# A change to a kernel

A Trainium2 kernel in Tile. Each change is traced through the code before it is run; then its result is given, and at the end why.

## The inputs

From the reference program:

~~~python
D_MODEL = 1024
BATCH = 1
SEQ = 256
DEPTH = 1
CHUNK = 64
GMLP_BLOCK = 128
GMLP_GROUPS = 4
GMLP_WIDTH = D_MODEL
GMLP_GROUP_DIM = GMLP_WIDTH // GMLP_GROUPS
SB_HEADS = 16
SB_HEAD_DIM = 64
SB_WIDTH = SB_HEADS * SB_HEAD_DIM
SB_QBLOCK = 128
D_FF = 2816
N_BRANCHES = 2
D_IN = 2 * GMLP_WIDTH + 3 * SB_WIDTH + N_BRANCHES * D_MODEL
EPS = 1e-6
DEPTH_2 = 2
N_HEADS = 16
HEAD_DIM = D_MODEL // N_HEADS
D_FF_2 = 4 * D_MODEL
N_A_LAYERS = DEPTH_2 // 2
N_B_LAYERS = DEPTH_2 - N_A_LAYERS
MOBA_BLOCK = 256
MOBA_TOPK = 3
MOBA_Q_CHUNK = 16
FOX_Q_BLOCK = 128
RMS_EPS = 1e-6
NEG_INF = -1e30
_drawn_inputs = setup_inputs
def setup_inputs(seed=0):
    out = dict(first_inputs(seed))
    for name, value in second_inputs(seed + 1).items():
        if name != "x":
            out[name + "_2"] = value
    return out
def setup_inputs(seed=0):
    import zlib
    import numpy as np
    out = dict(_drawn_inputs(seed))
    spreads = {}
    factors = {'b_gate': 5.164,
     'gmlp_ln_g': 4.17,
     'gmlp_ln_b': 3.738,
     'ff2_norm': 2.975,
     'attn_norm_2': 8.0,
     'kv_norm_2': 8.0,
     'mlp_norm_2': 3.553,
     'final_norm_2': 2.854}
    for name, (base, spread) in spreads.items():
        noise = np.random.default_rng([zlib.crc32(name.encode()), seed]).standard_normal(out[name].shape)
        drawn = base * np.exp(spread * noise) if base else spread * noise
        out[name] = __import__('jax').numpy.asarray(drawn.astype(out[name].dtype))
    for name, factor in factors.items():
        out[name] = (out[name] * factor).astype(out[name].dtype)
    return out
~~~

## The kernel

This version passes the check below. Parts that the changes do not touch are left out, as marked.

~~~python
from contextlib import ExitStack
import concourse.bass as bass
import concourse.tile as tile
from concourse import mybir
from concourse._compat import with_exitstack
F32 = mybir.dt.float32
F32R = mybir.dt.float32r
BF = mybir.dt.bfloat16
I32 = mybir.dt.int32
AF = mybir.ActivationFunctionType
OP = mybir.AluOpType
AX = mybir.AxisListType
D = 1024
T = 256
DFF = 2816
DFF2 = 4096
EPS = 1e-6
NEG = -1e30
RAW = 6
HI = 5
LO = 4
class Group:
    def __init__(self, ring, srcs, ktiles, xin, tok=False, stagger=0, wide=False):
        self.ring, self.srcs, self.ktiles, self.xin = ring, srcs, ktiles, xin
        self.tok, self.stagger, self.wide = tok, stagger, wide
        self.width = sum(c for _, _, c in srcs)
        self.banks = self.width // (128 if wide else 256)
        self.kph = 1024 // self.width
        self.ps = None
# ... lines 30 to 38 left out
):
    nc = tc.nc
    V, S, PE = nc.vector, nc.scalar, nc.tensor
    consts = ctx.enter_context(tc.tile_pool(name="consts", bufs=1))
    raws = ctx.enter_context(tc.tile_pool(name="raws", bufs=RAW))
    whis = ctx.enter_context(tc.tile_pool(name="whis", bufs=HI))
    wlos = ctx.enter_context(tc.tile_pool(name="wlos", bufs=LO))
    big = ctx.enter_context(tc.tile_pool(name="big", bufs=1))
    tmps = ctx.enter_context(tc.tile_pool(name="tmps", bufs=9))
    smalls = ctx.enter_context(tc.tile_pool(name="smalls", bufs=4))
    psum = ctx.enter_context(tc.tile_pool(name="psum", bufs=4, space=bass.MemoryType.PSUM))
    ctx.enter_context(tc.manual_schedule())
    def slot(i, shape, dt=F32, name="slot"):
        return big.tile(shape, dt, name=f"{name}{i}", tag=f"s{i}")
    def temp(dt=F32, name="tmp"):
        return tmps.tile([128, 768], dt, name=name, tag="tmp")
    def bank(ring):
        return psum.tile([128, 512], F32, name=f"ps{ring}", tag=f"ps{ring}")
    def flip(ring):
        return {"A": "B", "B": "A"}[ring]
    def both(ap):
        return ap.rearrange("p a t -> p (a t)")
    def raw32(ap):
        return ap.bitcast(F32)
    def v2(ap):
        return ap.rearrange("p (a b) -> p a b", a=2)
    def bc2(ap):
        return ap[:, None, :].to_broadcast([128, 2, T])
    halves, units, events, before, between = [], [], {}, {}, {}
    def at(u, fn, *a):
        events.setdefault(int(u), []).append((fn, a))
    def pre(u, fn, *a):
        before.setdefault(int(u), []).append((fn, a))
    def mid(u, fn, *a):
        between.setdefault(int(u), []).append((fn, a))
    def add(g):
        g.u0 = len(units)
        hs = []
        for k0 in range(0, g.ktiles, g.kph):
            hs.append(len(halves))
            halves.append((g, k0))
        n = len(hs) - g.stagger
        units.extend((g, [h]) for h in hs[:n])
        if g.stagger:
            units.append((g, hs[n:]))
        g.u1 = len(units) - 1
        return g
    raw_t, hi_t, lo_t = {}, {}, {}
    state = {"hi": 0, "lo": 0, "dma": 0}
    def issue_dma():
        h = state["dma"]
        if h >= len(halves):
            return
        state["dma"] += 1
        g, k0 = halves[h]
        t = raws.tile([128, g.kph, g.width], F32, name="raw", tag="raw")
        raw_t[h] = t
        off = 0
        for ap, c0, cols in g.srcs:
            ld = ap.shape[1]
            nc.sync.dma_start(
                t[:, :, off:off + cols],
                bass.AP(tensor=ap.tensor, offset=ap.offset + k0 * 128 * ld + c0,
                        ap=[[ld, 128], [128 * ld, g.kph], [1, cols]]))
            off += cols
    def split_hi(n):
        while state["hi"] <= min(n, len(halves) - 1):
            h = state["hi"]
            state["hi"] += 1
            hi_t[h] = whis.tile([128, 1024], F32R, name="whi", tag="whi")
            S.activation(hi_t[h], raw_t[h].rearrange("p k c -> p (k c)"), AF.Copy)
    def split_lo(n):
        while state["lo"] <= min(n, len(halves) - 1):
            h = state["lo"]
            state["lo"] += 1
            lo_t[h] = wlos.tile([128, 1024], F32R, name="wlo", tag="wlo")
            V.tensor_sub(lo_t[h], raw_t.pop(h).rearrange("p k c -> p (k c)"), raw32(hi_t[h]))
            issue_dma()
    def unit_mm(u):
        g, hs = units[u]
        if g.ps is None:
            g.ps = [bank(g.ring) for _ in range(g.banks)]
            g.started = [False] * g.banks
        seq = [(h, kl) for h in hs for kl in range(g.kph)]
        def mm(b, dst, lhsT, rhs, stop):
            PE.matmul(dst, lhsT, rhs, start=not g.started[b], stop=stop, skip_group_check=True)
            g.started[b] = True
        def ws(h, kl, b, parts=(0, 1, 2)):
            k = halves[h][1] + kl
            last = k == g.ktiles - 1
            if g.wide:
                col = kl * g.width + b * 128
                wh, wl = hi_t[h][:, col:col + 128], lo_t[h][:, col:col + 128]
                x = g.xin(k, b)
                if len(parts) == 3:
                    mm(b, g.ps[b][:, :T], wl, x[:, 0, :], False)
                    mm(b, g.ps[b], wh, both(x), last)
                for i in parts if len(parts) == 1 else ():
                    mm(b, g.ps[b][:, T:] if i == 1 else g.ps[b][:, :T], wl if i == 2 else wh,
                       x[:, int(i == 1), :], False)
                return
            for j in range(2):
                nt = 2 * b + j
                col = kl * g.width + nt * 128
                wh, wl = hi_t[h][:, col:col + 128], lo_t[h][:, col:col + 128]
                x = g.xin(k, nt)
                dst = g.ps[b][:, j * T:(j + 1) * T]
                for i in parts:
                    mm(b, dst, wl if i == 2 else wh, x[:, int(i == 1), :], last and j == 1 and i == 2)
        def tsm(h, kl, tok, chs):
            k = halves[h][1] + kl
            last = k == g.ktiles - 1
            nch = g.width // 512
            xh, xl = (g.xin(k, 0)[:, i, tok * 128:(tok + 1) * 128] for i in range(2))
            for ch in chs:
                col = kl * g.width + ch * 512
                b = tok * nch + ch
                mm(b, g.ps[b], xh, hi_t[h][:, col:col + 512], False)
                mm(b, g.ps[b], xh, lo_t[h][:, col:col + 512], False)
            for ch in chs:
                col = kl * g.width + ch * 512
                b = tok * nch + ch
                mm(b, g.ps[b], xl, hi_t[h][:, col:col + 512], last)
        if g.tok:
            nch = g.width // 512
            if len(hs) > 1:
                for b in range(g.banks):
                    for h, kl in seq:
                        tsm(h, kl, b // nch, (b % nch,))
            else:
                for h, kl in seq:
                    for tok in range(2):
                        tsm(h, kl, tok, range(nch))
        elif len(hs) > 1:
            for b in range(g.banks):
                for h, kl in seq:
                    ws(h, kl, b)
        elif u < 2:
            for b in range(g.banks):
                for i in range(3):
                    for h, kl in seq:
                        ws(h, kl, b, (i,))
        else:
            for h, kl in seq:
                for b in range(g.banks):
                    ws(h, kl, b)
    gains0 = tmps.tile([128, 768], F32, name="gains0", tag="tmp")
    V.memset(gains0[:, :128], 0.0)
    jp = consts.tile([128, 128], I32)
    nc.gpsimd.iota(jp, pattern=[[1, 128]], base=0, channel_multiplier=-1)
    ident = consts.tile([128, 128], F32)
    V.tensor_scalar(ident, jp, 0.0, None, op0=OP.is_equal)
    x_in = slot(0, [128, 2, D], name="xin")
    gains = consts.tile([128, 128], F32)
    V.memset(gains, 0.0)
    def rows(ap, r, n, dst=gains):
        nc.sync.dma_start(dst[r:r + n, :128], bass.AP(tensor=ap.tensor, offset=ap.offset, ap=[[128, n], [1, 128]]))
    def load_x(c0, cols):
        for t in range(2):
            nc.sync.dma_start(
                x_in[:, t, c0:c0 + cols],
                bass.AP(tensor=x.tensor, offset=x.offset + t * 128 * D + c0, ap=[[D, 128], [1, cols]]))
    load_x(0, 256)
    rows(ff1_norm, 0, 8, gains0)
    G_FF1, G_MIX, G_FF2, G_FIN, G_AT, G_KV, G_MLP, G_BG = 0, 8, 16, 24, 32, 48, 56, 72
    bs_bc = consts.tile([128, 4, 128], F32)
    w_s = consts.tile([128, 4, 128], F32)
    wf_raw = consts.tile([128, 8, 16], F32)
    bf_col = consts.tile([16, 1], F32)
    def load_consts():
        rows(mix_norm, G_MIX, 8)
        rows(ff2_norm, G_FF2, 8)
        rows(final_norm, G_FIN, 8)
        rows(attn_norm_2, G_AT, 16)
        rows(kv_norm_2, G_KV, 8)
        rows(mlp_norm_2, G_MLP, 16)
        rows(b_gate, G_BG, 16)
        for dst, ap, pat in (
                (w_s, gmlp_w_s, [[128, 128], [128 * 128, 4], [1, 128]]),
                (bs_bc, gmlp_b_s, [[0, 128], [128, 4], [1, 128]]),
                (wf_raw, w_f_2, [[16, 128], [128 * 16, 8], [1, 16]]),
                (bf_col, b_f_2, [[1, 16], [1, 1]])):
            nc.sync.dma_start(dst, bass.AP(tensor=ap.tensor, offset=ap.offset, ap=pat))
    gcol = consts.tile([128, 128], F32)
    gfa = consts.tile([128, 8], F32)
    ones = consts.tile([128, 128], F32)
    V.memset(ones, 1.0)
    eps = consts.tile([128, 1], F32)
    V.memset(eps, EPS)
    one = ones[:, 0:1]
    eps2 = consts.tile([128, 1], F32)
    V.memset(eps2, EPS * EPS)
    xT = consts.tile([128, 8, T], F32)
    identb = consts.tile([128, 128], BF)
    maskS = consts.tile([128, 2, 128], BF)
    maskF = consts.tile([128, 256], BF)
    tri = consts.tile([128, 128], F32R)
    nones = consts.tile([128, 128], F32R)
    dist = consts.tile([128, 384], F32)
    maskA = consts.tile([128, 384], F32)
    wmT = consts.tile([128, 4, 128], F32)
    def late_consts():
        V.tensor_copy(identb, ident)
        for j in range(2):
            V.tensor_scalar(maskS[:, j, :], jp, 0.0, NEG, op0=OP.is_le, op1=OP.mult)
            V.tensor_scalar(maskF[:, j * 128:(j + 1) * 128], jp, 0.0, NEG, op0=OP.is_gt, op1=OP.mult)
        V.tensor_scalar(tri, jp, 0.0, -1.0, op0=OP.is_le, op1=OP.mult)
        V.tensor_scalar(nones, ones, -1.0, None, op0=OP.mult)
        V.tensor_scalar(dist[:, 256:384], jp, -1.0, None, op0=OP.mult)
        V.tensor_copy(dist[:, 128:256], dist[:, 256:384])
        V.tensor_scalar(dist[:, 0:128], dist[:, 256:384], 128.0, None, op0=OP.add)
        V.memset(maskA[:, 0:128], 0.0)
        V.tensor_scalar(maskA[:, 128:256], jp, 0.0, NEG, op0=OP.is_gt, op1=OP.mult)
        V.tensor_scalar(maskA[:, 256:384], jp, 0.0, NEG, op0=OP.is_gt, op1=OP.mult)
    def w_s_prep(ring):
        p = bank(ring)
        for g in range(4):
            PE.transpose(p[:, g * 128:(g + 1) * 128], w_s[:, g, :], ident)
        V.tensor_copy(wmT, p.rearrange("p (g t) -> p g t", g=4))
        V.memset(wmT[64:128, :, 0:64], 0.0)
    def hn_tile():
        return [big.tile([128, 8, 2, T], F32R, name="hn", tag="hn")]
    def part(ts, k, i, n=1):
        per = 8 // len(ts) if len(ts) == 1 else 4
        v = ts[k // per][:, k % per:k % per + n, i, :]
        return v if n > 1 else v[:, 0, :]
    def xpair(ts, k):
        per = 8 // len(ts) if len(ts) == 1 else 4
        return ts[k // per][:, k % per]
    def split(hi, lo, src):
        S.activation(hi, src, AF.Copy)
        V.tensor_sub(lo, src, raw32(hi))
    def second(g, p, name="gs"):
        t = v2(temp(name=name)[:, :512])
        for j in range(2):
            S.activation(t[:, j, :], g.ps[2 * p + j][:, T:], AF.Copy)
        return t
    def first(g, p, t):
        for j in range(2):
            V.tensor_add(t[:, j, :], g.ps[2 * p + j][:, :T], t[:, j, :])
    def splits(n0, outs, i):
        for k in (n0, n0 + 1):
            for ts, cols in outs:
                if i == 0:
                    S.activation(part(ts, k, 0), xT[:, k, :], AF.Copy, scale=cols[:, k:k + 1])
                else:
                    V.scalar_tensor_tensor(part(ts, k, 1), xT[:, k, :], cols[:, k:k + 1], raw32(part(ts, k, 0)),
                                           op0=OP.mult, op1=OP.subtract)
    def resid(g, b, alpha, outs):
        xb = xT[:, 2 * b:2 * b + 2, :]
        V.scalar_tensor_tensor(xb, v2(g.ps[b]), alpha, xb, op0=OP.mult, op1=OP.add)
        splits(2 * b, outs, 0)
        splits(2 * b, outs, 1)
    def resid_wide(u, g, p, n0, alpha, outs):
        t = second(g, p, "rs")
        xb = xT[:, n0:n0 + 2, :]
        def add_on():
            V.scalar_tensor_tensor(xb, t, alpha, xb, op0=OP.mult, op1=OP.add)
            for j in range(2):
                V.scalar_tensor_tensor(xb[:, j, :], g.ps[2 * p + j][:, :T], alpha, xb[:, j, :],
                                       op0=OP.mult, op1=OP.add)
        pre(u + 1, add_on)
        mid(u + 1, splits, n0, outs, 0)
        pre(u + 2, splits, n0, outs, 1)
    R = {}
    def squares(half, cols=None):
        sq = []
        for b in (2 * half, 2 * half + 1):
            t = temp(name="sq")
            if cols is None:
                S.activation(v2(t[:, :512]), xT[:, 2 * b:2 * b + 2, :], AF.Square)
            else:
                for j in range(2):
                    k = 2 * b + j
                    S.activation(t[:, j * T:(j + 1) * T], xT[:, k, :], AF.Square, scale=cols[:, k:k + 1])
            sq.append(t[:, :512])
        return sq
    def norm_at(u, ring, two=False, cols=False, u0=None, fring=None):
        n = 512 if two else T
        gains_of = (None, gcol[:, G_FIN:G_FIN + 8]) if two else (None,)
        def a0():
            R.clear()
            R["acc"] = smalls.tile([128, 2, T], F32, name="acc", tag="acc", bufs=1)
            R["half"] = []
            for c in gains_of:
                sq = squares(0, c)
                V.tensor_add(sq[0], sq[0], sq[1])
                R["half"].append(sq[0])
        def a1():
            R["sq"] = [squares(1, c) for c in gains_of]
        def b():
            for i, (h, sq) in enumerate(zip(R["half"], R["sq"])):
                V.tensor_add(sq[0], sq[0], sq[1])
                V.tensor_add(h, h, sq[0])
                V.tensor_add(R["acc"][:, i, :], h[:, :T], h[:, T:])
        def c():
            p = bank(ring)
            R["p"] = p
            PE.matmul(p[:, :n], ones, both(R["acc"])[:, :n], start=True, stop=True)
            r = smalls.tile([128, T], F32, name="rstd", tag="rstd", bufs=2)
            S.activation(r, p[:, :T], AF.Sqrt, bias=eps, scale=1.0 / D)
            R["r"] = r
        def d():
            r = R["r"]
            V.reciprocal(r, r)
            if not two:
                e(r)
        def d2():
            r = smalls.tile([128, T], F32, name="rstd2", tag="rstd", bufs=2)
            S.activation(r, R["p"][:, :T], AF.Copy, scale=EPS)
            V.tensor_add(r, r, R["p"][:, T:2 * T])
            S.activation(r, r, AF.Sqrt, bias=eps2, scale=1.0 / D)
            V.reciprocal(r, r)
            e(r)
        def d3(ks):
            for k in ks:
                V.scalar_tensor_tensor(xT[:, k, :], xT[:, k, :], gcol[:, G_FIN + k:G_FIN + k + 1], R["r"],
                                       op0=OP.mult, op1=OP.mult)
        def e(r):
            R["bc"] = r
            if cols:
                rq = smalls.tile([128, T], F32, name="rq", tag="rq", bufs=1)
                V.tensor_scalar(rq, r, 0.125, None, op0=OP.mult)
                R["q"] = rq
        def f():
            r = R["bc"]
            p = bank(fring or ring)
            for t in range(2):
                PE.transpose(p[:, t * 128:(t + 1) * 128], r[:, t * 128:(t + 1) * 128], ident)
            rc = smalls.tile([128, 2], F32, name="rcol", tag="rcol", bufs=2)
            V.tensor_copy(rc, p[:, :T].rearrange("p (t c) -> p t c", t=2)[:, :, 0])
            R["col"] = rc
        pre(u + 1 if u0 is None else u0, a0)
        pre(u + 2, a1)
        mid(u + 2, b)
        v = u + 4 if two else u + 3
        at(v, c)
        if two:
            pre(v + 1, d2)
            pre(v + 4, d)
            for i in range(4):
                pre(v + 5 + i, d3, (2 * i, 2 * i + 1))
        else:
            pre(v + 1, d)
        if cols:
            at(v + 3, f)
    def colsof(base, i=0):
        return gcol[:, base + 8 * i:base + 8 * i + 8]
    A, B = "A", "B"
    cur = {}
    def hn_in(k, nt):
        return xpair(cur["hn"], k)
    def fixed_in(name):
        def f(k, nt):
            ts = cur[name]
            assert (id(ts), k) in ready, (name, k)
            return xpair(ts, k)
        return f
    ready = set()
    def hidden(name, slots):
        def mk():
            cur[name] = [slot(i, [128, 4, 2, T], F32R, name=name) for i in slots]
        return mk
    def put_hidden(u, name, nt, src):
        ts = cur[name]
        def lo():
            V.tensor_sub(part(ts, nt, 1, 2), src, raw32(part(ts, nt, 0, 2)))
            ready.update((id(ts), nt + j) for j in range(2))
        S.activation(part(ts, nt, 0, 2), src, AF.Copy)
        pre(u + 1, lo)
    def ffn(ring, name, wg, wu, wd, slots):
        r, lead = ring, None
        for i in range(DFF // 256):
            g = add(Group(r, [(wg, 256 * i, 256), (wu, 256 * i, 256)], 8, hn_in, wide=True))
            if lead is None:
                lead = g
                at(g.u0, hidden(name, slots))
                norm_at(g.u0, flip(r), u0=None if g.u0 else 2)
            def gate2(g=g):
                g.gate = second(g, 0, "gt")
            def gate1(g=g):
                first(g, 0, g.gate)
                V.tensor_mul(g.gate, g.gate, bc2(R["bc"]))
            def gate0(g=g):
                S.activation(g.gate, g.gate, AF.Silu)
                g.up = second(g, 1, "ut")
            def up1(g=g):
                first(g, 1, g.up)
                V.tensor_mul(g.up, g.up, bc2(R["bc"]))
                V.tensor_mul(g.up, g.up, g.gate)
            def up0(g=g, i=i):
                put_hidden(g.ev + 2, name, 2 * i, g.up)
            g.ev = max(g.u1, lead.u0 + 4)
            at(g.ev, gate2)
            pre(g.ev + 1, gate1)
            mid(g.ev + 1, gate0)
            pre(g.ev + 2, up1)
            mid(g.ev + 2, up0)
            r = flip(r)
        return down(r, wd, DFF // 128, fixed_in(name))
    def down(r, w, ktiles, xin, stagger=2):
        return [add(Group((r, flip(r))[i], [(w, 512 * i, 512)], ktiles, xin, stagger=i * stagger, wide=True))
                for i in range(2)]
    g1, u1, d1 = ff1_w_gate[0], ff1_w_up[0], ff1_w_down[0]
    ff1 = ffn(A, "ffa", g1, u1, d1, (1, 2, 3, 4, 5, 6))
    def resid_to(gs, alpha, bases, second=(8, 2)):
        outs = []
        def mk():
            cur["hn"] = hn_tile()
            outs.append((cur["hn"], bases[0]()))
        def mk2():
            if len(bases) > 1:
                cur["hn2"] = [slot(i, [128, 4, 2, T], F32R, name="kv") for i in second]
                outs.append((cur["hn2"], bases[1]()))
        at(gs[0].u1, mk)
        at(gs[0].u1, mk2)
        for i in range(4):
            if len(gs) > 1:
                g, p = gs[i // 2], i % 2
                u = g.u1 + p * (1 if g.stagger else 2)
                at(u, lambda u=u, g=g, p=p, i=i: resid_wide(u, g, p, 2 * i, alpha, outs))
            else:
                at(gs[0].u1 + i // 2, lambda i=i: resid(gs[0], i, alpha, outs))
    resid_to(ff1, 0.5, [lambda: colsof(G_MIX)])
    win = w_in[0]
    r = flip(ff1[1].ring)
    gates = []
    for i in range(4):
        gates.append(add(Group(r, [(win, 5120 + i * 512, 512)], 8, hn_in, wide=True)))
        r = flip(r)
    norm_at(gates[0].u0, flip(gates[0].ring), cols=True, fring=gates[0].ring)
    at(gates[0].u0 + 1, late_consts)
    at(gates[0].u0 + 1, w_s_prep, flip(gates[0].ring))
    lnp = {}
    def ln_load():
        lnp["t"] = slot(2, [128, 2, D], name="lnp")
        for i, ap in enumerate((gmlp_ln_g, gmlp_ln_b)):
            S.dma_start(lnp["t"][:, i, :], bass.AP(tensor=ap.tensor, offset=ap.offset, ap=[[0, 128], [1, D]]))
    at(gates[0].u0 + 3, ln_load)
    def gate_evac(u, g, q, p):
        i, nt = q // 2, 4 * (q % 2) + 2 * p
        if nt == 0:
            cur["gate", i] = slot((0, 7)[i], [128, 8, T], name="gate")
        t = second(g, p, "gl")
        def g1():
            first(g, p, t)
            V.tensor_mul(t, t, bc2(R["bc"]))
        def g0():
            for j in range(2):
                S.activation(cur["gate", i][:, nt + j, :], t[:, j, :], AF.Sigmoid,
                             bias=gcol[:, G_BG + 8 * i + nt + j:G_BG + 8 * i + nt + j + 1])
        pre(u + 1, g1)
        mid(u + 1, g0)
    for q, g in enumerate(gates):
        for p in range(2):
            u = max(g.u1, gates[0].u0 + 4) + p
            at(u, gate_evac, u, g, q, p)
    gv = add(Group(r, [(win, D, D)], 8, hn_in, tok=True))
    gu = []
    for i in range(2):
        r = flip(r)
        gu.append(add(Group(r, [(win, 512 * i, 512)], 8, hn_in, wide=True)))
    def gv_evac(b):
        if b == 0:
            cur["gv"] = slot(8, [128, 2, D], name="gv")
        t, ch = divmod(b, 2)
        S.activation(cur["gv"][:, t, ch * 512:(ch + 1) * 512], gv.ps[b], AF.Gelu, scale=R["col"][:, t:t + 1])
    def gu_evac(u, b):
        if b == 0:
            cur["u"] = slot(1, [128, 8, T], name="u")
        t = second(gu[b // 2], b % 2, "ul")
        def g1():
            first(gu[b // 2], b % 2, t)
            V.tensor_mul(t, t, bc2(R["bc"]))
        pre(u + 1, g1)
        mid(u + 1, S.activation, cur["u"][:, 2 * b:2 * b + 2, :], t, AF.Gelu)
    def ln_stats():
        mv = smalls.tile([128, 8, 2], F32, name="mv", tag="mv", bufs=1)
        for i in range(8):
            t, g = divmod(i, 4)
            st = smalls.tile([128, 6], F32, name="st", tag="st", bufs=4)
            V.bn_stats(st, cur["gv"][:, t, g * 256:(g + 1) * 256])
            V.bn_aggr(mv[:, i, :], st)
        rs = smalls.tile([128, 8], F32, name="lnr", tag="lnr", bufs=1)
        S.activation(rs, mv[:, :, 1], AF.Sqrt, bias=eps, scale=1.0)
        V.reciprocal(rs, rs)
        lnp["mv"], lnp["rs"] = mv, rs
    def ln_apply(hf, t):
        for g in (2 * hf, 2 * hf + 1):
            i = 4 * t + g
            xg = cur["gv"][:, t, g * 256:(g + 1) * 256]
            V.tensor_scalar(xg, xg, lnp["mv"][:, i, 0:1], lnp["rs"][:, i:i + 1],
                            op0=OP.subtract, op1=OP.mult)
        c = slice(hf * 512, (hf + 1) * 512)
        xt = cur["gv"][:, t, c]
        V.tensor_mul(xt, xt, lnp["t"][:, 0, c])
        V.tensor_add(xt, xt, lnp["t"][:, 1, c])
    SP = r
    def spatial_pe(b):
        p = cur["sp", b] = bank(SP)
        for j in range(2):
            ct = 2 * b + j
            for n in range(2):
                PE.matmul(p[:, (2 * j + n) * 128:(2 * j + n + 1) * 128],
                          cur["gv"][:, n, ct * 128:(ct + 1) * 128], wmT[:, b, :], start=True, stop=True)
    def spatial_evac(u, b):
        if b == 0:
            cur["ya"] = [slot(i, [128, 4, 2, T], F32R, name="ya") for i in (3, 4)]
        t = temp(name="sm")
        V.tensor_add(t[:, :512].rearrange("p (a b) -> p a b", a=4),
                     cur["sp", b].rearrange("p (a b) -> p a b", a=4),
                     bs_bc[:, b, None, :].to_broadcast([128, 4, 128]))
        V.tensor_mul(v2(t[:, :512]), v2(t[:, :512]), cur["u"][:, 2 * b:2 * b + 2, :])
        yh, yl = (part(cur["ya"], 2 * b, i, 2) for i in range(2))
        S.activation(yh, v2(t[:, :512]), AF.Copy)
        mid(u, V.tensor_sub, yl, v2(t[:, :512]), raw32(yh))
# ... lines 555 to 572 left out
        def b():
            for i in range(2):
                V.tensor_sub(qk[:, 2 * i + 1], ts[i], raw32(qk[:, 2 * i]))
            cur["qk", gi] = qk
        pre(u + 1, b)
    def v_evac(g, ch, s):
        if ch == 0:
            cur["v"] = slot(s, [128, 2, D], name="v")
        for t in range(2):
            S.activation(cur["v"][:, t, ch * 512:(ch + 1) * 512], g.ps[t], AF.Copy, scale=R["col"][:, t:t + 1])
    def qkv_groups(ring, wq, q0, wk, k0, wv, v0, kin, slots, vslot, wait=0):
        def xin(k, nt):
            return hn_in(k, nt) if nt < 2 else kin(k, nt)
        qs = []
        def qk(gi):
            g = add(Group(ring, [(wq, q0 + 256 * gi, 256), (wk, k0 + 256 * gi, 256)], 8, xin))
            g.ev = max(g.u1, qs[0].u0 + wait + gi if qs else g.u0 + wait)
            at(g.ev, qk_evac, g.ev, g, gi, slots)
            qs.append(g)
        def vg(ch):
            g = add(Group(ring, [(wv, v0 + 512 * ch, 512)], 8, kin, tok=True))
            at(g.u1, v_evac, g, ch, vslot)
            vs.append(g)
        vs = []
        qk(0)
        qk(1)
        vg(0)
        qk(2)
        vg(1)
        qk(3)
        return qs, vs
    def pair_units(qs, vs, step, lag, first=1):
        us = []
        for p in range(8):
            u = max(qs[p // 2].ev + 1, vs[p // 4].u1 + 1 - lag, qs[0].u0 + first)
            if us:
                u = max(u, us[-1] + step)
            us.append(u)
        return us
    def qk_of(p):
        qk = cur["qk", p // 2]
        return [qk[:, i, p % 2, :] for i in range(4)]
    def pv(u, p, w, O, name):
# ... lines 616 to 625 left out
        S.activation(part(ts, p, 0), O[:, 0:256], AF.Copy)
        def lo():
            V.tensor_sub(part(ts, p, 1), O[:, 0:256], raw32(part(ts, p, 0)))
            ready.add((id(ts), p))
        pre(u + 1, lo)
    def scores(banks, c, n, left, right, cl, cr, start):
        for i, j in ((0, 0), (0, 1), (1, 0)):
            for h in range(2):
                rw = slice(64 * h, 64 * h + 64)
                PE.matmul(banks[h][:, c:c + n], left[i][rw, cl:cl + 128], right[j][rw, cr:cr + n],
                          start=start and i + j == 0, stop=i == 1, skip_group_check=True)
    sb = {}
    def stick_1(ring, p):
        qh, ql, kh, kl = qk_of(p)
        hb = [bank(ring), bank(ring)]
        sb[p] = hb
        scores(hb, 0, 256, (kh, kl), (qh, ql), 0, 0, True)
        scores(hb, 256, 128, (kh, kl), (qh, ql), 128, 128, False)
        a = temp(name="za")
        for h in range(2):
            PE.matmul(v2(hb[h])[:, :, 0:128], identb, maskS, start=False, stop=True, skip_group_check=True)
            V.tensor_scalar(a[:, h * 384:h * 384 + 384], hb[h][:, :384], 30.0, None, op0=OP.min)
        sb[p, "a"] = a
    def stick_2(p):
        a = sb[p, "a"]
        S.activation(a, a, AF.Exp)
        S.activation(a, a, AF.Ln, bias=one)
    def stick_2b(p):
        hb = sb[p]
        a = sb[p, "a"]
        for h in range(2):
            ah = a[:, h * 384:h * 384 + 384]
            V.tensor_max(ah, hb[h][:, :384], ah)
        h, l = temp(F32R, name="sph"), temp(F32R, name="spl")
        S.activation(h, a, AF.Copy)
        sb[p, "s"] = (h, l)
    def stick_2c(p):
        h, l = sb[p, "s"]
        V.tensor_sub(l, sb[p, "a"], raw32(h))
# ... lines 665 to 676 left out
    def stick_4(u, p):
        pv(u, p, sb[p, "w"], sb[p][0], "yb")
    QR = flip(SP)
# ... lines 680 to 693 left out
    def brA_evac(g, i, b):
        n0 = 4 * i + 2 * b
        ga = cur["gate", 0][:, n0:n0 + 2, :]
        V.tensor_mul(ga, ga, v2(g.ps[b]))
    for i, g in enumerate(brA):
        for b in range(2):
            at(g.u1, brA_evac, g, i, b)
    def brB_evac(banks):
        if banks[0] == 0:
            cur["mg"] = [slot(i, [128, 4, 2, T], F32R, name="mg") for i in (3, 4)]
        ts = []
        mg = cur["mg"]
        def lo(i):
            b = banks[i]
            V.tensor_sub(part(mg, 2 * b, 1, 2), ts[i], raw32(part(mg, 2 * b, 0, 2)))
            ready.update((id(mg), 2 * b + j) for j in range(2))
# ... lines 710 to 722 left out
    ff2 = ffn(flip(wout[1].ring), "ffb", ff2_w_gate[0], ff2_w_up[0], ff2_w_down[0], (5, 6, 7, 8, 0, 1))
    resid_to(ff2, 0.5, [lambda: gfa])
    def soft_1(ring, p, terms, ct=None):
        qh, ql, kh, kl = qk_of(p)
# ... lines 727 to 731 left out
        mx = smalls.tile([128, 2, 2], F32, name="mx", tag="mx", bufs=3)
# ... lines 733 to 746 left out
    def soft_2(p):
        s, mx = sb[p, "s"]
        sm = smalls.tile([128, 4], F32, name="sm", tag="smx", bufs=3)
        V.memset(sm, 0.0)
        cols = ((0, 256), (256, 384), (384, 640), (640, 768))
        for i, (a, b) in enumerate(cols):
            S.activation(s[:, a:b], s[:, a:b], AF.Exp, bias=mx[:, i:i + 1], accum_out=sm[:, i:i + 1])
        sb[p, "m"] = sm
    def soft_2b(p):
        s, sm = sb[p, "s"][0], sb[p, "m"]
        V.reciprocal(sm, sm)
        for i, (a, b) in enumerate(((0, 256), (256, 384), (384, 640), (640, 768))):
            V.tensor_scalar(s[:, a:b], s[:, a:b], sm[:, i:i + 1], None, op0=OP.mult)
# ... lines 760 to 771 left out
    def soft_4(u, p, name):
        pv(u, p, sb[p, "w"], sb[p][0], name)
    slopes = [2.0 ** (-8.0 * (i + 1) / 16) for i in range(16)]
    def moba_bias(h):
        if h % 5 == 0 and h < 15:
            cur["bias", h // 5] = slot(2 + h // 5, [128, 5, 384], name="bias")
        if h < 15:
            bt = cur["bias", h // 5][:, h % 5, :]
        else:
            bt = cur["bias", 3] = consts.tile([128, 384], F32, name="bias15")
        V.scalar_tensor_tensor(bt, dist, -slopes[h], maskA, op0=OP.mult, op1=OP.add)
    def moba_terms(h):
        bt = cur["bias", h // 5][:, h % 5, :] if h < 15 else cur["bias", 3]
        return bt[:, :256], bt[:, 256:]
    def fox_terms(h):
        ncb = cur["ncb"][h // 8][:, h % 8, :]
        return ncb, ncb[:, :128]
    def soft_attention(qs, vs, ring, name, terms, first, ct=None):
        for p, u in enumerate(pair_units(qs, vs, 2, 2, first)):
            at(u, soft_1, ring, p, terms, ct)
            at(u, soft_2, p)
            (at if any(g.ev == u + 1 for g in qs) else mid)(u + 1, soft_2b, p)
            at(u + 2, soft_3, p)
            at(u + 3, soft_4, u + 3, p, name)
    def mlp(ring, name, w, slots):
        r, lead = ring, None
        for i in range(8):
            g = add(Group(r, [(w, 512 * i, 512)], 8, hn_in, wide=True))
            if i == 0:
                at(g.u0, hidden(name, slots))
                norm_at(g.u0, flip(r))
            def evac(u, g, i, p):
                t = second(g, p, "rl")
                def e1():
                    first(g, p, t)
                    V.scalar_tensor_tensor(t, t, 0.0, bc2(R["bc"]), op0=OP.max, op1=OP.mult)
                def e0():
                    S.activation(t, t, AF.Square)
                    put_hidden(u + 1, name, 4 * i + 2 * p, t)
                pre(u + 1, e1)
                mid(u + 1, e0)
            lead = g if i == 0 else lead
            for p in range(2):
                u = max(g.u1, lead.u0 + 4) + p
                at(u, evac, u, g, i, p)
            r = flip(r)
        return r
    for h in range(16):
        at(ff2[0].u0 - 43 + h, moba_bias, h)
    wqkv = moba_w_qkv_2[0]
    r = flip(ff2[1].ring)
    qs, vs = qkv_groups(r, wqkv, 0, wqkv, D, wqkv, 2 * D, hn_in, (1, 7), 0, wait=7)
    norm_at(qs[0].u0, flip(r), two=True, cols=True)
    at(qs[0].u1, hidden("oa", (8, 5)))
    wo = add(Group(r, [(w_o_2[0], 0, D)], 8, fixed_in("oa"), stagger=2))
    soft_attention(qs, vs, flip(r), "oa", moba_terms, 8)
    resid_to([wo], 1.0, [lambda: colsof(G_MLP)])
    r = mlp(flip(r), "ma", w_up_2[0], (2, 3, 4, 0, 1, 6, 7, 5))
    dn = down(r, w_down_2[0], 32, fixed_in("ma"))
    resid_to(dn, 1.0, [lambda: colsof(G_AT, 1), lambda: colsof(G_KV)])
    def kv_in(k, nt):
        return xpair(cur["hn2"], k)
    FR = flip(dn[1].ring)
    FP = flip(FR)
    qs, vs = qkv_groups(FR, fox_w_q_2[0], 0, w_kv_2, 0, w_kv_2, D, kv_in, (0, 1), 6, wait=5)
    norm_at(qs[0].u0, FP, cols=True)
    fx = {}
    def fox_f0():
        fx["wf"] = wf = slot(7, [128, 2, 8, 128], F32R, name="wf")
        nc.gpsimd.memset(raw32(wf), 0.0)
        split(wf[:, 0, :, 0:16], wf[:, 1, :, 0:16], wf_raw)
        fx["sel"] = sel = slot(3, [128, 16, 128], F32R, name="sel")
        V.tensor_copy(sel, ident[:, 0:16, None].to_broadcast([128, 16, 128]))
    def fox_f1():
        wf = fx["wf"]
        p = bank(FP)
        for k in range(8):
            h, l = (kv_in(k, 0)[:, i, :] for i in range(2))
            PE.matmul(p[:, :T], wf[:, 0, k, :], h, start=k == 0, stop=False, skip_group_check=True)
            PE.matmul(p[:, :T], wf[:, 0, k, :], l, start=False, stop=False, skip_group_check=True)
            PE.matmul(p[:, :T], wf[:, 1, k, :], h, start=False, stop=k == 7, skip_group_check=True)
        fx["p"] = p
    def fox_f2():
        fv, av = temp(name="f")[:16, :T], temp(name="fa")[:16, :T]
        V.tensor_mul(fv, fx["p"][:16, :T], R["bc"][:16, :])
        V.tensor_scalar(fv, fv, bf_col[:, 0:1], None, op0=OP.add)
        V.tensor_scalar(av, fv, -30.0, None, op0=OP.max)
        S.activation(av, av, AF.Exp, scale=-1.0)
        S.activation(av, av, AF.Ln, bias=one[:16])
        fx["f"] = fv, av
        fx["cpad"] = cpad = temp(name="cpad")
        nc.gpsimd.memset(cpad[:, :512], 0.0)
    def fox_f3():
        fv, av = fx["f"]
        cpad = fx["cpad"]
        V.scalar_tensor_tensor(fv, av, -1.0, fv, op0=OP.mult, op1=OP.min)
        V.tensor_tensor_scan(cpad[:16, :T], one[:16].to_broadcast([16, T]), fv, 0.0, OP.mult, OP.add)
        V.tensor_scalar(cpad[:16, T:512], cpad[:16, :T], -1.0, None, op0=OP.mult)
        ch, cl = temp(F32R, name="cph"), temp(F32R, name="cpl")
        split(ch[:, :T], cl[:, :T], cpad[:, T:512])
        fx["cc"] = (fx["sel"], ch, cl)
    def fox_f3b():
        cpad = fx["cpad"]
        p = bank(FP)
        for t in range(2):
            PE.transpose(p[:, t * 128:(t + 1) * 128], cpad[:, t * 128:(t + 1) * 128], ident)
        ct = smalls.tile([128, 2, 16], F32, name="ct", tag="ct", bufs=1)
        for t in range(2):
            V.tensor_copy(ct[:, 1 - t, :], p[:, t * 128:t * 128 + 16])
        cur["ct"] = ct
        cur["ncb"] = [slot(4, [128, 8, T], name="ncb"), slot(5, [128, 8, T], name="ncb")]
    def fox_f4(j):
        sel, ch, cl = fx["cc"]
        for b in range(2 * j, 2 * j + 2):
            p = bank(FP)
            for i in range(2):
                h = 2 * b + i
                for c, s in enumerate((ch, cl)):
                    PE.matmul(p[:, i * T:(i + 1) * T], sel[:, h, :], s[:, :T], start=c == 0, stop=c == 1,
                              skip_group_check=True)
            dst = cur["ncb"][b // 4][:, 2 * b % 8:2 * b % 8 + 2, :]
            S.activation(dst, v2(p), AF.Copy)
# ... lines 894 to 907 left out
    last = add(Group(r, [(w_down_2[1], 0, D)], 32, fixed_in("mb"), tok=True, stagger=4))
    fin = {}
    def x_back():
        fin["x"] = slot(2, [128, 2, D], name="xtok")
        gs = big.tile([128, 2, D], F32, name="fings", tag="hn")
# ... lines 913 to 922 left out
    def finish():
        sss, rs, ys = [], [], {}
        for t in range(2):
            sss.append(smalls.tile([128, 3], F32, name="ss", tag="ss", bufs=2))
            rs.append(smalls.tile([128, 1], F32, name="fr", tag="fr", bufs=2))
            V.memset(sss[t], 0.0)
        def add(t, hf, n=1):
            w = 512 // n
            for i in range(n):
                c = hf * 512 + i * w
                xh = fin["x"][:, t, c:c + w]
                V.tensor_add(xh, xh, last.ps[2 * t + hf][:, i * w:(i + 1) * w])
                S.activation(fin["sq"][:, c:c + w], xh, AF.Square, accum_out=sss[t][:, hf + i:hf + i + 1])
        def gain(t, hf):
            y = ys[t, hf] = temp(name="yo")[:, :512]
            V.tensor_mul(y, fin["x"][:, t, hf * 512:(hf + 1) * 512], fin["g"][:, hf * 512:(hf + 1) * 512])
        def norm(t):
            V.reduce_sum(rs[t], sss[t], axis=AX.X)
            S.activation(rs[t], rs[t], AF.Sqrt, bias=eps, scale=1.0 / D)
        def store(t):
            V.reciprocal(rs[t], rs[t])
            V.tensor_scalar(ys[t, 0], ys[t, 0], rs[t], None, op0=OP.mult)
            if t:
                S.activation(ys[t, 1], ys[t, 1], AF.Copy, scale=rs[t])
            else:
                V.tensor_scalar(ys[t, 1], ys[t, 1], rs[t], None, op0=OP.mult)
            for hf in range(2):
                (S if t and hf else nc.sync).dma_start(
                    bass.AP(tensor=out.tensor, offset=out.offset + t * 128 * D + hf * 512,
                            ap=[[D, 128], [1, 512]]), ys[t, hf])
        add(0, 0)
        gain(0, 0)
        add(0, 1)
        gain(0, 1)
        norm(0)
        store(0)
        add(1, 0)
        gain(1, 0)
        add(1, 1, 2)
        gain(1, 1)
        norm(1)
        store(1)
    at(last.u1 - 3, S.preload_act_table, AF.Sqrt)
    at(last.u1, finish)
    issue_dma()
    load_x(256, 256)
    issue_dma()
    load_x(512, 512)
    for _ in range(RAW - 2):
        issue_dma()
    S.preload_act_table(AF.Copy)
    p = bank(A)
    warm = bank(A)
    def warm_up(n):
        for _ in range(n):
            PE.transpose(warm[:, :128], ident, ident)
    cur["hn"] = hn_tile()
    xps = {}
    def first_half():
        g = halves[0][0]
        state["hi"] = state["lo"] = 1
        wh, wl = whis.tile([128, 1024], F32R, name="whi", tag="whi"), wlos.tile([128, 1024], F32R, name="wlo", tag="wlo")
        hi_t[0], lo_t[0] = wh, wl
        wh, wl = (t.rearrange("p (k c) -> p k c", c=g.width) for t in (wh, wl))
        w = raw_t.pop(0)
        parts = [slice(i * 128, i * 128 + 128) for i in range(g.banks)]
        return ([lambda c=c: S.activation(wh[:, :, c], w[:, :, c], AF.Copy) for c in parts],
                [lambda c=c: V.tensor_sub(wl[:, :, c], w[:, :, c], raw32(wh[:, :, c])) for c in parts])
    def x_turn(b):
        xps[b] = bank(B)
        for t in range(2):
            for j in range(2):
                k = 2 * b + j
                PE.transpose(xps[b][:, j * T + t * 128:j * T + (t + 1) * 128],
                             x_in[:, t, k * 128:(k + 1) * 128], ident)
    def x_bank(b, whi=(), wlo=()):
        if b not in xps:
            x_turn(b)
        p = xps[b]
        for j in range(2):
            S.activation(part(cur["hn"], 2 * b + j, 0), p[:, j * T:(j + 1) * T], AF.Copy,
                         scale=gcol[:, 2 * b + j:2 * b + j + 1])
        for fn in whi:
            fn()
        for j in range(2):
            k = 2 * b + j
            V.scalar_tensor_tensor(part(cur["hn"], k, 1), p[:, j * T:(j + 1) * T], gcol[:, k:k + 1],
                                   raw32(part(cur["hn"], k, 0)), op0=OP.mult, op1=OP.subtract)
        for fn in wlo:
            fn()
    warm_up(10)
    x_turn(0)
    PE.transpose(p[:, :128], gains0[:, :128], ident)
    V.tensor_copy(gcol[:, 0:8], p[:, 0:8])
    warm_up(6)
    x_bank(0, *first_half())
    issue_dma()
    x_bank(1)
    warm_up(6)
    def x_keep():
        for b in range(4):
            if b % 2:
                V.tensor_copy(xT[:, 2 * b:2 * b + 2, :], v2(xps[b]))
            else:
                S.activation(xT[:, 2 * b:2 * b + 2, :], v2(xps[b]), AF.Copy)
    for i, fn in ((1, x_keep), (1, lambda: x_bank(3)), (0, lambda: x_bank(2))):
        events.setdefault(i, []).insert(0, (fn, ()))
    def all_gains():
        p = bank(A)
        PE.transpose(p[:, :128], gains, ident)
        V.tensor_copy(gcol[:, 8:128], p[:, 8:128])
        V.tensor_mul(gfa, gcol[:, G_FIN:G_FIN + 8], gcol[:, G_AT:G_AT + 8])
    at(2, load_consts)
    at(7, all_gains)
    for u in range(len(units)):
        for fn, a in before.get(u, []):
            fn(*a)
        split_hi(units[u][1][-1] + HI - 2)
        split_lo(units[u][1][-1] + LO - 2)
        for fn, a in between.get(u, []):
            fn(*a)
        unit_mm(u)
        for fn, a in events.get(u, []):
            fn(*a)
    for u in sorted(events):
        assert u < len(units), u
_INS = [
    "x", "ff1_norm", "ff1_w_gate", "ff1_w_up", "ff1_w_down", "mix_norm", "w_in", "b_gate", "gmlp_ln_g",
    "gmlp_ln_b", "gmlp_w_s", "gmlp_b_s", "w_branch_a", "w_branch_b", "w_out", "ff2_norm", "ff2_w_gate",
    "ff2_w_up", "ff2_w_down", "final_norm", "attn_norm_2", "moba_w_qkv_2", "fox_w_q_2", "w_o_2",
    "kv_norm_2", "w_kv_2", "w_f_2", "b_f_2", "mlp_norm_2", "w_up_2", "w_down_2", "final_norm_2",
]
_OUTS = [((1, 256, 1024), "float32")]
def kernel(**inputs):
# ... lines 1057 to 1060 left out
    from concourse.bass_utils import run_bass_kernel_spmd as _run
    nc = _bacc.Bacc("TRN2", target_bir_lowering=False, num_devices=1)
    arrays, args = {}, []
    for name in _INS:
        a = _np.ascontiguousarray(inputs[name])
        arrays[f"in_{name}_dram"] = a
        args.append(nc.dram_tensor(f"in_{name}_dram", a.shape, _mybir.dt.from_np(a.dtype), kind="ExternalInput").ap())
    for i, (shape, dtype) in enumerate(_OUTS):
        dt = _mybir.dt.from_np(_np.dtype(dtype))
        args.append(nc.dram_tensor(f"out_{i}_dram", shape, dt, kind="ExternalOutput").ap())
# ... lines 1071 to 1076 left out
~~~

## The check

Each version is built for the chip and then run in the instruction-level simulator with its race detector on. The run must end, and the outputs must be finite and agree with the reference within bounds. A version can fail by a data race, a semaphore race, a deadlock, NaN or inf, wrong values, a read of memory that it has not written, or a refusal by the build. The simulator fills memory that was never written with NaN and refuses most reads of bytes that still belong to an earlier tile. Tile gives a tile its slot at its first write; tiles of one tag take their slots in the order in which the code first writes them, while other ready work may be reordered; a deadlock over slots is found when the kernel is built. The race detector takes semaphore waits and drains, with what follows from them, as order. Queue order serves between TensorE's matmuls and transposes, except in the row-tile case below; on another engine it does not order a compute instruction's write after an earlier compute instruction's read, whatever the distance. It also counts as data races, when nothing orders them, two engines on one PSUM bank and 32-partition quadrant, reads included; two matmuls from different row tiles of one tiling mode into one bank and quadrant; and two Pool instructions in which different Q7 cores both read or both write the same 16 partitions, the cores being counted from each operand's start partition. A wait on an engine's compute instruction covers its earlier compute instructions. Most reads of SBUF or PSUM bytes last written under another tensor's name are refused, padding included.

## Change 1, to the kernel above

~~~diff
--- before.py
+++ after.py
@@ -130,9 +130,10 @@
                 col = kl * g.width + b * 128
                 wh, wl = hi_t[h][:, col:col + 128], lo_t[h][:, col:col + 128]
                 x = g.xin(k, b)
-                if len(parts) == 3:
-                    mm(b, g.ps[b][:, :T], wl, x[:, 0, :], False)
-                    mm(b, g.ps[b], wh, both(x), last)
+                if parts == "hi":
+                    mm(b, g.ps[b], wh, both(x), False)
+                elif parts == "lo":
+                    mm(b, g.ps[b][:, :T], wl, x[:, 0, :], last)
                 for i in parts if len(parts) == 1 else ():
                     mm(b, g.ps[b][:, T:] if i == 1 else g.ps[b][:, :T], wl if i == 2 else wh,
                        x[:, int(i == 1), :], False)
@@ -171,17 +172,19 @@
                         tsm(h, kl, tok, range(nch))
         elif len(hs) > 1:
             for b in range(g.banks):
-                for h, kl in seq:
-                    ws(h, kl, b)
+                for i in ("hi", "lo") if g.wide else ((0, 1, 2),):
+                    for h, kl in seq:
+                        ws(h, kl, b, i)
         elif u < 2:
             for b in range(g.banks):
                 for i in range(3):
                     for h, kl in seq:
                         ws(h, kl, b, (i,))
         else:
-            for h, kl in seq:
-                for b in range(g.banks):
-                    ws(h, kl, b)
+            for i in ("hi", "lo") if g.wide else ((0, 1, 2),):
+                for h, kl in seq:
+                    for b in range(g.banks):
+                        ws(h, kl, b, i)
     gains0 = tmps.tile([128, 768], F32, name="gains0", tag="tmp")
     V.memset(gains0[:, :128], 0.0)
     jp = consts.tile([128, 128], I32)
@@ -191,15 +194,14 @@
     x_in = slot(0, [128, 2, D], name="xin")
     gains = consts.tile([128, 128], F32)
     V.memset(gains, 0.0)
-    def rows(ap, r, n, dst=gains):
-        nc.sync.dma_start(dst[r:r + n, :128], bass.AP(tensor=ap.tensor, offset=ap.offset, ap=[[128, n], [1, 128]]))
-    def load_x(c0, cols):
-        for t in range(2):
-            nc.sync.dma_start(
-                x_in[:, t, c0:c0 + cols],
-                bass.AP(tensor=x.tensor, offset=x.offset + t * 128 * D + c0, ap=[[D, 128], [1, cols]]))
-    load_x(0, 256)
-    rows(ff1_norm, 0, 8, gains0)
+    def rows(ap, r, n, dst=gains, eng=nc.sync):
+        eng.dma_start(dst[r:r + n, :128], bass.AP(tensor=ap.tensor, offset=ap.offset, ap=[[128, n], [1, 128]]))
+    def load_x(eng, b):
+        eng.dma_start(
+            x_in[:, :, b * 256:(b + 1) * 256],
+            bass.AP(tensor=x.tensor, offset=x.offset + b * 256, ap=[[D, 128], [128 * D, 2], [1, 256]]))
+    rows(ff1_norm, 0, 8, gains0, S)
+    load_x(nc.sync, 0)
     G_FF1, G_MIX, G_FF2, G_FIN, G_AT, G_KV, G_MLP, G_BG = 0, 8, 16, 24, 32, 48, 56, 72
     bs_bc = consts.tile([128, 4, 128], F32)
     w_s = consts.tile([128, 4, 128], F32)
@@ -237,19 +239,22 @@
     dist = consts.tile([128, 384], F32)
     maskA = consts.tile([128, 384], F32)
     wmT = consts.tile([128, 4, 128], F32)
-    def late_consts():
-        V.tensor_copy(identb, ident)
-        for j in range(2):
-            V.tensor_scalar(maskS[:, j, :], jp, 0.0, NEG, op0=OP.is_le, op1=OP.mult)
-            V.tensor_scalar(maskF[:, j * 128:(j + 1) * 128], jp, 0.0, NEG, op0=OP.is_gt, op1=OP.mult)
-        V.tensor_scalar(tri, jp, 0.0, -1.0, op0=OP.is_le, op1=OP.mult)
-        V.tensor_scalar(nones, ones, -1.0, None, op0=OP.mult)
-        V.tensor_scalar(dist[:, 256:384], jp, -1.0, None, op0=OP.mult)
-        V.tensor_copy(dist[:, 128:256], dist[:, 256:384])
-        V.tensor_scalar(dist[:, 0:128], dist[:, 256:384], 128.0, None, op0=OP.add)
-        V.memset(maskA[:, 0:128], 0.0)
-        V.tensor_scalar(maskA[:, 128:256], jp, 0.0, NEG, op0=OP.is_gt, op1=OP.mult)
-        V.tensor_scalar(maskA[:, 256:384], jp, 0.0, NEG, op0=OP.is_gt, op1=OP.mult)
+    def late_consts(i):
+        if i == 0:
+            V.tensor_copy(identb, ident)
+            for j in range(2):
+                V.tensor_scalar(maskS[:, j, :], jp, 0.0, NEG, op0=OP.is_le, op1=OP.mult)
+                V.tensor_scalar(maskF[:, j * 128:(j + 1) * 128], jp, 0.0, NEG, op0=OP.is_gt, op1=OP.mult)
+        elif i == 1:
+            V.tensor_scalar(tri, jp, 0.0, -1.0, op0=OP.is_le, op1=OP.mult)
+            V.tensor_scalar(nones, ones, -1.0, None, op0=OP.mult)
+            V.tensor_scalar(dist[:, 256:384], jp, -1.0, None, op0=OP.mult)
+            V.tensor_copy(dist[:, 128:256], dist[:, 256:384])
+        else:
+            V.tensor_scalar(dist[:, 0:128], dist[:, 256:384], 128.0, None, op0=OP.add)
+            V.memset(maskA[:, 0:128], 0.0)
+            V.tensor_scalar(maskA[:, 128:256], jp, 0.0, NEG, op0=OP.is_gt, op1=OP.mult)
+            V.tensor_scalar(maskA[:, 256:384], jp, 0.0, NEG, op0=OP.is_gt, op1=OP.mult)
     def w_s_prep(ring):
         p = bank(ring)
         for g in range(4):
@@ -306,7 +311,8 @@
         for b in (2 * half, 2 * half + 1):
             t = temp(name="sq")
             if cols is None:
-                S.activation(v2(t[:, :512]), xT[:, 2 * b:2 * b + 2, :], AF.Square)
+                src = v2(xps[b]) if R["first"] else xT[:, 2 * b:2 * b + 2, :]
+                S.activation(v2(t[:, :512]), src, AF.Square)
             else:
                 for j in range(2):
                     k = 2 * b + j
@@ -318,19 +324,18 @@
         gains_of = (None, gcol[:, G_FIN:G_FIN + 8]) if two else (None,)
         def a0():
             R.clear()
+            R["first"] = u == 0
             R["acc"] = smalls.tile([128, 2, T], F32, name="acc", tag="acc", bufs=1)
-            R["half"] = []
-            for c in gains_of:
-                sq = squares(0, c)
-                V.tensor_add(sq[0], sq[0], sq[1])
-                R["half"].append(sq[0])
+            R["half"] = [squares(0, c) for c in gains_of]
         def a1():
             R["sq"] = [squares(1, c) for c in gains_of]
-        def b():
-            for i, (h, sq) in enumerate(zip(R["half"], R["sq"])):
+            for sq in R["half"]:
                 V.tensor_add(sq[0], sq[0], sq[1])
-                V.tensor_add(h, h, sq[0])
-                V.tensor_add(R["acc"][:, i, :], h[:, :T], h[:, T:])
+        def b(i):
+            h, sq = R["half"][i][0], R["sq"][i]
+            V.tensor_add(sq[0], sq[0], sq[1])
+            V.tensor_add(h, h, sq[0])
+            V.tensor_add(R["acc"][:, i, :], h[:, :T], h[:, T:])
         def c():
             p = bank(ring)
             R["p"] = p
@@ -370,7 +375,9 @@
             R["col"] = rc
         pre(u + 1 if u0 is None else u0, a0)
         pre(u + 2, a1)
-        mid(u + 2, b)
+        mid(u + 2, b, 0)
+        if two:
+            mid(u + 3, b, 1)
         v = u + 4 if two else u + 3
         at(v, c)
         if two:
@@ -428,7 +435,7 @@
                 V.tensor_mul(g.up, g.up, g.gate)
             def up0(g=g, i=i):
                 put_hidden(g.ev + 2, name, 2 * i, g.up)
-            g.ev = max(g.u1, lead.u0 + 4)
+            g.ev = max(g.u1, lead.u0 + 4 + (lead.u0 == 0))
             at(g.ev, gate2)
             pre(g.ev + 1, gate1)
             mid(g.ev + 1, gate0)
@@ -439,6 +446,9 @@
     def down(r, w, ktiles, xin, stagger=2):
         return [add(Group((r, flip(r))[i], [(w, 512 * i, 512)], ktiles, xin, stagger=i * stagger, wide=True))
                 for i in range(2)]
+    at(11, w_s_prep, A)
+    for i in range(3):
+        at(13 + 2 * i, late_consts, i)
     g1, u1, d1 = ff1_w_gate[0], ff1_w_up[0], ff1_w_down[0]
     ff1 = ffn(A, "ffa", g1, u1, d1, (1, 2, 3, 4, 5, 6))
     def resid_to(gs, alpha, bases, second=(8, 2)):
@@ -467,8 +477,6 @@
         gates.append(add(Group(r, [(win, 5120 + i * 512, 512)], 8, hn_in, wide=True)))
         r = flip(r)
     norm_at(gates[0].u0, flip(gates[0].ring), cols=True, fring=gates[0].ring)
-    at(gates[0].u0 + 1, late_consts)
-    at(gates[0].u0 + 1, w_s_prep, flip(gates[0].ring))
     lnp = {}
     def ln_load():
         lnp["t"] = slot(2, [128, 2, D], name="lnp")
@@ -817,7 +825,7 @@
             r = flip(r)
         return r
     for h in range(16):
-        at(ff2[0].u0 - 43 + h, moba_bias, h)
+        at(ff2[0].u0 + 2 + h, moba_bias, h)
     wqkv = moba_w_qkv_2[0]
     r = flip(ff2[1].ring)
     qs, vs = qkv_groups(r, wqkv, 0, wqkv, D, wqkv, 2 * D, hn_in, (1, 7), 0, wait=7)
@@ -965,12 +973,14 @@
     at(last.u1 - 3, S.preload_act_table, AF.Sqrt)
     at(last.u1, finish)
     issue_dma()
-    load_x(256, 256)
+    load_x(S, 1)
+    S.preload_act_table(AF.Sqrt)
     issue_dma()
-    load_x(512, 512)
-    for _ in range(RAW - 2):
+    load_x(S, 2)
+    issue_dma()
+    load_x(S, 3)
+    for _ in range(RAW - 3):
         issue_dma()
-    S.preload_act_table(AF.Copy)
     p = bank(A)
     warm = bank(A)
     def warm_up(n):
@@ -1025,7 +1035,7 @@
                 V.tensor_copy(xT[:, 2 * b:2 * b + 2, :], v2(xps[b]))
             else:
                 S.activation(xT[:, 2 * b:2 * b + 2, :], v2(xps[b]), AF.Copy)
-    for i, fn in ((1, x_keep), (1, lambda: x_bank(3)), (0, lambda: x_bank(2))):
+    for i, fn in ((2, x_keep), (1, lambda: x_bank(3)), (0, lambda: x_bank(2))):
         events.setdefault(i, []).insert(0, (fn, ()))
     def all_gains():
         p = bank(A)
~~~

### Trace

1. The hunks, in order.
- `ws` (wide): the `len(parts) == 3` arm becomes the arms "hi" (`wh` against 512 columns) and "lo" (`wl` against columns 0 to 255).
- `unit_mm`: wide groups run a "hi" pass and then a "lo" pass over a unit.
- `rows` and `load_x`: an engine argument is added; one DMA now fills a 256-column block of `x_in` (tag s0) for both token halves.
- `late_consts` is cut in three.
- `squares` reads `xps` instead of `xT` in the first norm.
- `a0`, `a1`, `b`: the adds move, `b` takes an index, and `mid(u + 3, b, 1)` is added when `two`.
- `g.ev` of the first ffn becomes one unit later for group 0.
- `w_s_prep` moves to event 11 on ring A (tag psA, 4 banks); `late_consts` moves to events 13, 15 and 17. The old calls go.
- `moba_bias` moves to `ff2[0].u0 + 2 + h` (tags s2, s3, s4).
- Startup: x blocks 1 to 3 load on the Scalar queue, the Sqrt table is preloaded, and `x_keep` moves to event 2.

2. Does the new matmul order open an accumulation group correctly? The first matmul on bank b of a wide group at u >= 2 is now `mm(b, g.ps[b], wh, both(x), False)`, with start set over all 512 columns. The next k-tiles add, and "lo" adds into columns 0 to 255. The Trainium skill's PSUM page says that the first matmul clears the bits of the whole bank and later ones add where the bit is set. "hi" has length 2, so the `for i in parts` loop is empty. Units 0 and 1 still pass `(i,)`, and by unit 2 `started[b]` is True. Same products, same sum.

3. Does the upper half lack a stop? The last "lo" stops on columns 0 to 255 only. The same page says that `last_mm` has no effect on the data, and the group check is skipped. For a two-half staggered unit, `split_hi` reaches h+4 (halves h to h+4, 5 slots) and `split_lo` reaches h+3 (4 slots). Every operand of both passes is present.

4. Is the x load right? Destination `x_in[:, :, b*256:(b+1)*256]` is [128, 2, 256]; source `[[D,128],[128*D,2],[1,256]]` at offset b*256. Element (p, t, c) is row t*128+p, column b*256+c. Blocks 0 to 3 cover all 1024 columns. The `gains0` memset precedes its DMA and touches the same tile, so Tile draws that edge. Closed.

5. Does the first norm read filled banks? `x_bank(0)` and `x_bank(1)` run at startup, `x_bank(2)` at event 0 and `x_bank(3)` at event 1. `a0` and `a1` run in pre(2), and `x_keep` at event 2. All four psB slots hold `xps` until then. The next psB tile is `c` at event 3, after every reader in code order. Group 1 takes its four at unit 4, after the Sqrt read in `c`. No cycle here.

6. Do the split norm adds overrun the 9 tmp slots? With `two`, `a0` makes 4 tiles and `a1` makes 4 more before any add: 8. The `rs` tiles of `resid_wide` are consumed by pre(u+1), before `a1`. `b(0)` at mid(u+2) and `b(1)` at mid(u+3) both precede `c` at event u+4. Eight fit in nine.

7. Does the later `g.ev` collide? Group 0 of ffa: gate2 at 5, gate1 pre(6), up1 pre(7). Its banks 0 and 1 are last read in pre(6), banks 2 and 3 in pre(7). `all_gains` takes a psA slot at event 7 and group 2 takes four at unit 8. All four readers lie earlier in code order.

8. Is a psA slot free for `w_s_prep` at event 11? Group width is 512, kph = 2, so 8 k-tiles make 4 halves and 4 units. Group 0 is units 0 to 3 on A, group 1 is 4 to 7 on B, group 2 is 8 to 11 on A, group 3 is 12 to 15 on B. At unit 8, `g.ps = [bank(g.ring) for _ in range(g.banks)]` makes four psA tiles, and the pool has bufs=4. The tile of `w_s_prep` is therefore a fifth psA tile while group 2 holds all four.

9. When are group 2's banks read? Its ev is max(11, 5) = 11. `at(11, w_s_prep, A)` is registered before `ffn` is called, so it runs ahead of `gate2` in the list of event 11. The readers are gate2 (Scalar, banks 0 and 1, event 11, after), gate1 (Vector, banks 0 and 1, pre(12)), then the `second(g, 1, "ut")` read at mid(12) and up1 at pre(13). No group 2 bank has completed its readers before `w_s_prep`, and each needs a Vector `first` that comes later.

10. What follows on the queues? `PE.transpose(p[:, ...], w_s[:, g, :], ident)` waits for a released psA bank. The earliest release needs `V.tensor_add(t[:, j, :], g.ps[2 * p + j][:, :T], ...)` in gate1. Ahead of it on Vector stands `V.tensor_copy(wmT, p.rearrange(...))`, which waits for the transposes. The cycle is transpose, gate1 add, `wmT` copy, transpose. Could Vector take gate1 first? The pools run under `tc.manual_schedule()`, and the code places each evacuation by unit, which points to kept order per engine. Only a scheduler that lifts gate1 above the copy would escape.

11. Did the old position have this shape? It was event `gates[0].u0 + 1` on the ring of `ff1[1]`, whose last `add_on` was pre(`gates[0].u0 + 1`), earlier in code. The old call had a free bank. The new one has none on A, while group 1's psB banks were last read in pre(9).

12. Remaining moves. `late_consts` at 13, 15 and 17 reads only `jp`, `ident`, `ones` and `dist`, written earlier in V order with Tile's edges. `moba_bias` ends at `ff2[0].u0 + 17`; the two down groups span 11 and 10 units, so it ends before attention. ffb uses slots 5, 6, 7, 8, 0 and 1, so s2 to s4 do not meet it. `soft_1` is partly left out, and its bias reads begin at least 8 units into qkv.

13. Weighing. The arithmetic, the first norm and the loads close. The fault met first is the fifth psA tile at event 11, whose slot depends on a Vector instruction queued behind its own consumer. With order kept, this is certain on every schedule and should show as a slot deadlock at build. The remaining doubt is whether the scheduler may reorder Vector.

Verdict before the run: it deadlocks (chance of passing: 14 in 100).

### Result

The version deadlocked.

~~~text
DeadlockException: Deadlock detected!
Tile psA_599 (needed by I-600, InstMatmult from kernel.py::261) is waiting for a slot of tag 'psA' (without tag= or offset=, a tile's tag is its name) of pool 'psum' (bufs=4); all of that tag's slots are held by psA_504, psA_505, psA_506, psA_507.
Tile raw_616 (needed by I-617, InstDMACopy from kernel.py::99) is waiting for a slot of tag 'raw' (without tag= or offset=, a tile's tag is its name) of pool 'raws' (bufs=6); all of that tag's slots are held by raw_431, raw_462, raw_497, raw_532, raw_557, raw_580.
If the tiles on a line above must be live at the same time, raise bufs= for their tag or give some of them another tag.
  line 1081, in kernel: with _tile.TileContext(nc) as tc:
~~~

## Trying a fix

Steps 8 to 10 found this fault: psA_599, written by the transpose at line 261, is the `w_s_prep` tile, and psA_504 to psA_507 are group 2's banks. The `raw_616` line follows from the stalled Vector queue. A repair can give `w_s_prep` a bank whose readers come earlier; step 11 names ring B.

~~~diff
--- before.py
+++ after.py
@@ -447,5 +447,5 @@
         return [add(Group((r, flip(r))[i], [(w, 512 * i, 512)], ktiles, xin, stagger=i * stagger, wide=True))
                 for i in range(2)]
-    at(11, w_s_prep, A)
+    at(11, w_s_prep, B)
     for i in range(3):
         at(13 + 2 * i, late_consts, i)
~~~

Group 1 took four psB tiles at unit 4 and `up1` reads the last of them in pre(9), so event 11 finds ring B free. Group 3 takes four at unit 12; one waits only for the `wmT` copy, already queued ahead of its evacuation. The early move of `w_s_prep` stays. What remains is a second fault that the build stop hid, in the first norm, the Scalar-queue loads or the bias slots; the printed orders of all three close. Chance of passing: 87 in 100.

The patched version passed the check.

The run confirms that ring B has a bank for `w_s_prep` at event 11 and that the check finds no second fault behind the stop; the patched version was not run on a chip. The patch cures the fault. It keeps the early move and gives up only the choice of ring A. The other hunks passed together, so none is proven alone.

## Why change 1 failed

The deciding rule is the slot wait: a tile of a full tag waits until an earlier one has had its last use, and under `tc.manual_schedule()` each engine kept the code's order. It comes from the build's message together with the event lists. Before the change, `w_s_prep` ran at `gates[0].u0 + 1` on `flip(gates[0].ring)`, after the last `add_on` reading that ring's down group, so a free bank was at hand.

On a chip. The build stops while the instructions are being ordered, so no program exists and nothing reaches a chip.

The trace in hindsight. Steps 8 to 10 reached the cause, and their counts hold. One detail is false: step 12 says that `jp` was written in V order, but `nc.gpsimd.iota` writes it on the Pool engine, so Tile's edge orders that read. The verdict does not rest on it. The result settles the doubt left in steps 10 and 13: the scheduler did not lift `gate1` above the copy. The raw-slot wait was not foreseen. Step 12 touched the left-out `soft_1`, but the finding does not rest on it. The patched version keeps the other hunks and passes, which agrees with what steps 2 to 7 and 12 conclude about them.

To carry over. When a helper that takes a PSUM tile moves to another unit or ring of a manually scheduled kernel, count the live tiles of that tag at that unit. Then see whether the instructions that free a slot stand, on their engine, behind the helper's own consumer, including the order within one event list.
